# A change to a kernel

A Trainium2 kernel in raw Bass. Each change is traced through the code before it is run; then its result is given, and at the end why.

## The inputs

From the reference program:

~~~python
D_MODEL = 1024
BATCH = 1
SEQ = 256
DEPTH = 2
N_MIXERS = 2
MIX_WIDTH = D_MODEL
MEM_TOKENS = 256
MEM_HEADS = 4
MEM_WIDTH = MIX_WIDTH // 4
MEM_HEAD_DIM = MEM_WIDTH // MEM_HEADS
MAIN_WIDTH = MIX_WIDTH - MEM_WIDTH
ML_HEADS = 4
ML_HEAD_DIM = MAIN_WIDTH // ML_HEADS
ML_CHUNK = 64
CONV_WIDTH = 4
MLA_HEADS = 6
MLA_NOPE = 128
MLA_ROPE = 64
MLA_QK = MLA_NOPE + MLA_ROPE
MLA_V = MAIN_WIDTH // MLA_HEADS
Q_LORA = 384
KV_LORA = 128
ROPE_THETA = 10000.0
Q_BLOCK = 128
D_FF = 3584
N_EXPERTS = 8
TOP_K = 2
EPS = 1e-6
ML_IN = 4 * MAIN_WIDTH + 2 * ML_HEADS + MEM_WIDTH
MLA_IN = Q_LORA + KV_LORA + MLA_ROPE + MEM_WIDTH
kernel_name = "hybrid_mlstm_mla_memory_moe"
_drawn_inputs = setup_inputs
def setup_inputs(seed: int = 0) -> dict:
    key = jax.random.key(seed)
    ks = iter(jax.random.split(key, 48))
    f32 = jnp.float32
    nrm = lambda shape, fan_in: jax.random.normal(next(ks), shape, f32) * fan_in ** -0.5
    gain = lambda n: 1.0 + 0.02 * jax.random.normal(next(ks), (n,), f32)
    x = jax.random.normal(next(ks), (BATCH, SEQ, D_MODEL), f32)
    mem = jax.random.normal(next(ks), (BATCH, MEM_TOKENS, D_MODEL), f32)
    offset = jax.random.randint(next(ks), (BATCH, 1), 0, 1024, dtype=jnp.int32)
    positions = offset + jnp.arange(SEQ, dtype=jnp.int32)[None, :]
    return {
        "x": x, "mem": mem, "positions": positions,
        "mem_norm": gain(D_MODEL), "w_mem_kv": nrm((D_MODEL, 2 * MEM_WIDTH), D_MODEL),
        "ln_mix0": gain(D_MODEL), "w_in0": nrm((D_MODEL, ML_IN), D_MODEL),
        "conv_w0": nrm((CONV_WIDTH, 2 * MAIN_WIDTH), CONV_WIDTH),
        "b_i0": 0.1 * jax.random.normal(next(ks), (ML_HEADS,), f32),
        "b_f0": 3.0 + 0.1 * jax.random.normal(next(ks), (ML_HEADS,), f32),
        "h_norm0": gain(ML_HEAD_DIM), "mq_norm0": gain(MEM_HEAD_DIM), "mk_norm0": gain(MEM_HEAD_DIM),
        "w_out0": nrm((MIX_WIDTH, D_MODEL), MIX_WIDTH),
        "ln_ffn0": gain(D_MODEL), "w_gate0": nrm((D_MODEL, D_FF), D_MODEL),
        "w_up0": nrm((D_MODEL, D_FF), D_MODEL), "w_down0": nrm((D_FF, D_MODEL), D_FF),
        "ln_mix1": gain(D_MODEL), "w_in1": nrm((D_MODEL, MLA_IN), D_MODEL),
        "cq_norm1": gain(Q_LORA), "ckv_norm1": gain(KV_LORA),
        "w_uq1": nrm((Q_LORA, MLA_HEADS * MLA_QK), Q_LORA),
        "w_ukv1": nrm((KV_LORA, MLA_HEADS * (MLA_NOPE + MLA_V)), KV_LORA),
        "q_norm1": gain(MLA_QK), "k_norm1": gain(MLA_QK),
        "mq_norm1": gain(MEM_HEAD_DIM), "mk_norm1": gain(MEM_HEAD_DIM),
        "w_out1": nrm((MIX_WIDTH, D_MODEL), MIX_WIDTH),
        "ln_ffn1": gain(D_MODEL), "w_router1": nrm((D_MODEL, N_EXPERTS), D_MODEL),
        "we_gate1": nrm((N_EXPERTS, D_MODEL, D_FF), D_MODEL),
        "we_up1": nrm((N_EXPERTS, D_MODEL, D_FF), D_MODEL),
        "we_down1": nrm((N_EXPERTS, D_FF, D_MODEL), D_FF),
    }
def setup_inputs(seed=0):
    import zlib
    import numpy as np
    out = dict(_drawn_inputs(seed))
    spreads = {}
    factors = {'mem_norm': 3.296,
     'b_i0': 64.0,
     'mq_norm0': 8.0,
     'mk_norm0': 4.388,
     'ln_mix1': 3.004,
     'cq_norm1': 4.691,
     'ckv_norm1': 3.122,
     'q_norm1': 2.763,
     'k_norm1': 4.873,
     'mq_norm1': 8.0,
     'mk_norm1': 8.0,
     'ln_ffn1': 4.959}
    for name, (base, spread) in spreads.items():
        noise = np.random.default_rng([zlib.crc32(name.encode()), seed]).standard_normal(out[name].shape)
        drawn = base * np.exp(spread * noise) if base else spread * noise
        out[name] = __import__('jax').numpy.asarray(drawn.astype(out[name].dtype))
    for name, factor in factors.items():
        out[name] = (out[name] * factor).astype(out[name].dtype)
    return out
~~~

## The kernel

This version passes the check below. Parts that the changes do not touch are left out, as marked.

~~~python
from contextlib import ExitStack
import concourse.bass as bass
from concourse import mybir
F32 = mybir.dt.float32
F32R = mybir.dt.float32r
I32 = mybir.dt.int32
ALU = mybir.AluOpType
ACT = mybir.ActivationFunctionType
AX = mybir.AxisListType.X
P = 128
EPS = 1e-6
ROPE_THETA = 10000.0
# ... lines 13 to 19 left out
RAW_SLOTS = 6
# ... lines 21 to 31 left out
):
    _, S, D = x.shape
    TB = S // P
    KD = D // P
# ... lines 36 to 51 left out
    NE = w_router1.shape[1]
    FF = w_gate0.shape[1]
    FC = 512
    NF = FF // FC
    FB = FC // P
    NU_MAX = 3
    UNITS = NE + NU_MAX
    assert (S, D, MD, LD, AH, QL) == (256, 1024, 64, 192, 6, 384) and FF % FC == 0
    with ExitStack() as ctx:
        sem_of = {}
        def sem(name):
            if name not in sem_of:
                sem_of[name] = ctx.enter_context(nc.semaphore(name))
            return sem_of[name]
        def sb(name, shape, dt=F32, scope=ctx):
            return scope.enter_context(nc.sbuf_tensor(name, shape, dt))
        B = [ctx.enter_context(nc.psum_tensor(f"bank{i}", [P, 512], F32)) for i in range(8)]
# ... lines 69 to 74 left out
        xr = sb("xr", [P, TB, D])
        ident = sb("ident", [P, P])
        ones = sb("ones", [P, P])
        upto = sb("upto", [P, 2, P])
        before = sb("before", [P, P])
        negmask = sb("negmask", [P, 3, P])
# ... lines 81 to 86 stand in the diff
        convw = sb("convw", [P, TAPS * QKB])
        hnorm_bc = sb("hnorm_bc", [P, LD])
        qrope_bc = sb("qrope_bc", [P, ROPE])
        krope_bc = sb("krope_bc", [P, ROPE])
# ... lines 91 to 98 stand in the diff
        stat = sb("stat", [P, 5, 40])
        kmT = sb("kmT", [P, 2, S])
        vm = sb("vm", [P, TB, MEMW])
        small = sb("small", [P, 64])
        msmall = sb("msmall", [P, 4, TB * MH])
        rows, at = {}, 0
# ... lines 105 to 109 left out
        G = {name: a for name, (a, _) in rows.items()}
        y = xr
        qmT = sb("qmT", [P, 2, S])
        part = ExitStack()
# ... lines 114 to 125 left out
        part = ExitStack()
# ... lines 127 to 140 left out
        part = ExitStack()
        with part:
            aT_hi = sb("aT_hi", [P, FB, S], F32R, scope=part)
            aT_lo = sb("aT_lo", [P, FB, S], F32R, scope=part)
            silu_g = sb("silu_g", [P, FB * S], scope=part)
            act_f = sb("act_f", [P, FB * S], scope=part)
            ys_hi = sb("ys_hi", [P, D], F32R, scope=part)
# ... lines 148 to 167 stand in the diff
        x_rows = nc.dram_tensor("x_rows", [S + P, D], F32, kind="Internal").ap()
# ... lines 169 to 198 left out
        first, chunks = chunks, chunks_b
# ... lines 200 to 210 left out
        C_MOE = C_IN1 + len(chunks)
        sizes = {i: s for i, (s, _) in enumerate(first)} | {C_IN1 + i: s for i, (s, _) in enumerate(chunks)}
        straight = {i: v for i, (_, v) in enumerate(first)} | {C_IN1 + i: v for i, (_, v) in enumerate(chunks)}
        UP, DOWN = (KD // 2, FC), (2, D)
# ... lines 215 to 225 left out
        TERMS = ((0, 0), (0, 1), (1, 0))
        xT = (xT_hi, xT_lo)
        wS = (w_hi, w_lo)
        aT = (aT_hi, aT_lo)
        F = lambda ap: ap.bitcast(F32)
# ... lines 231 to 233 left out
        TILE_OUT0, TILE_IN1, TILE_OUT1 = 5, 7, 15
        tile_bank = lambda t, tb: B[4 + 2 * (t % 2) + tb]
        def copied(t):
            return t + 1 if t <= TILE_OUT0 else t
# ... lines 238 to 272 left out
                def step(c, f, last=None, more=more):
                    for w in (gate, up):
                        for j in range(2):
                            fetch(c, UP, w(j, f), more)
                            c += 1
                    if last is not None:
                        for j in range(2):
                            fetch(c, DOWN, down(j, last), more)
                            c += 1
# ... lines 282 to 317 left out
            sp.wait_ge(sem("units_known"), 1)
# ... lines 319 to 327 left out
        def _(pool):
            n = 0
            def step(ins):
                nonlocal n
                n += 1
                ins.then_inc(sem("pool_step"), 1)
# ... lines 334 to 349 left out
            pool.wait_ge(sem("pool_step"), n)
# ... lines 351 to 356 stand in the diff
            for j in range(HALF):
                freq = float(ROPE_THETA ** (-j / HALF))
                step(pool.memset(angle[:, 0, :, j:j + 1], freq))
# ... lines 360 to 367 stand in the diff
            for rows in (x_rows, h_rows):
                pool.dma_start(rows[S:S + P, :], y_out[:, :]).then_inc(sem("scattered"), 16)
            pool.wait_ge(sem("x_rows_here"), 16)
# ... lines 371 to 374 left out
            for u in range(NE - 1):
                pool.wait_ge(sem("slots_known"), u + 2)
                pool.wait_ge(sem("gather_psum"), 2 * u + 2)
                pool.indirect_dma_start(xg[:, :], None, x_rows,
                                        bass.IndirectOffsetOnAxis(ap=rows_next[:, 0:1], axis=0)).then_inc(
# ... lines 380 to 386 left out
            pool.dma_start(h[:, :, :], tokens(h_rows)).then_inc(sem("h_back"), 16)
        @block.tensor
        def _(pe):
            def mm(o, a, b, start, stop, **kw):
                return pe.matmul(o, a, b, start=start, stop=stop, skip_group_check=True, **kw)
            def transpose_rows(src, nk, bank0=0, normed=None, after=None):
                for t in range(TB):
                    if after is not None:
                        pe.wait_ge(sem(after[0]), after[1] + t + 1)
                    if normed is not None:
                        pe.wait_ge(sem("rows_normed"), normed + t + 1)
                    for k in range(0, nk, 2):
                        for kk in (k, k + 1):
                            last = pe.transpose(B[bank0 + k // 2][:, (kk - k) * S + t * P:(kk - k) * S + (t + 1) * P],
                                                src(t, kk), ident[:, :])
                        if t == TB - 1:
                            last.then_inc(sem("xT_psum"), 1)
            def keep_busy(n, bank):
                for _ in range(n):
                    pe.transpose(B[bank][:, 0:P], ident[:, :], ident[:, :])
# ... lines 407 to 431 left out
                            pe.wait_ge(sem("xT_ready"), ready + turn_order[ks[k0] // 2])
# ... lines 433 to 443 left out
                    pe.wait_ge(sem("tile_evacuated"), copied(t - 2))
# ... lines 445 to 448 left out
                pe.wait_ge(sem("tile_evacuated"), copied(t - 2))
# ... lines 450 to 467 left out
            pe.wait_ge(sem("xT_ready"), 2)
            columns(full(C_MEM, 512), 512, B[0:2], ready=0)
            pe.wait_ge(sem("xT_ready"), 6)
            proj(full(C_GM, 264), 264, ready=4)
            def gates_turned():
                pe.wait_ge(sem("tile_evacuated"), 1)
# ... lines 474 to 579 left out
            pe.wait_ge(sem("tile_evacuated"), 3)
# ... lines 581 to 592 left out
                        pe.wait_ge(sem("xT_ready"), ready + max(j + 1, 2))
# ... lines 594 to 647 left out
                pe.wait_ge(sem("tile_evacuated"), copied(TILE_IN1))
# ... lines 649 to 653 left out
            pe.wait_ge(sem("tile_evacuated"), copied(TILE_IN1 + 1))
# ... lines 655 to 664 left out
            pe.wait_ge(sem("tile_evacuated"), copied(TILE_IN1 + 7))
# ... lines 666 to 744 left out
            pe.wait_ge(sem("xT_ready"), 23)
            values(2)
            probs_turned(4)
# ... lines 748 to 786 stand in the diff
                pe.wait_ge(sem("turned"), u + 1)
                pe.wait_ge(sem("slots_known"), u + 1)
                turn(u + 1)
# ... lines 790 to 799 left out
            def e_in(c, which, more):
                for j in range(4):
                    pe.wait_ge(lo_ready, 2 * c + j + 1 + 2 * more)
                    w = [split_piece(x, c + j // 2, UP, j % 2) for x in wS]
                    for i in range(2):
                        k = 2 * j + i
                        for a, b in TERMS:
                            last = mm(B[which][:, :], xT[a][:, k, 0:P], w[b][:, i, :],
                                      start=(k == 0 and (a, b) == (0, 0)), stop=(k == KD - 1 and (a, b) == TERMS[-1]))
                    last.then_inc(piece_used, 1)
            def e_turn(n):
                pe.wait_ge(sem("eact_done"), n + 1)
# ... lines 812 to 825 left out
            def back(v):
                pe.wait_ge(sem("ys_ready"), 2 * v + 2)
                pe.wait_ge(sem("onehotT_ready"), v + 1)
                for t in range(TB):
                    for half in range(2):
                        if t:
                            pe.wait_ge(sem("h_added"), 4 * v + half + 1)
                        for n, ys in enumerate((ys_hi, ys_lo)):
# ... lines 834 to 844 stand in the diff
                def e_step(i, start):
                    c, m = C_MOE + 4, more + 6 * i
                    pe.wait_ge(sem("esilu_done"), n0 + i + 1)
# ... lines 848 to 864 left out
                    return
# ... lines 866 to 877 stand in the diff
            pe.wait_ge(sem("units_known"), 1)
# ... lines 879 to 884 stand in the diff
        def _(act):
            steps = [0]
            def step(ins):
                steps[0] += 1
                ins.then_inc(sem("act_step"), 1)
            def settle():
                act.wait_ge(sem("act_step"), steps[0])
            done = [0]
            def split_high(p, shape, more=0, lap=0):
# ... lines 894 to 898 left out
                act.activation(split_piece(w_hi, c, shape, half), raw_piece(c, shape, half), ACT.Copy).then_inc(hi_ready, 1)
# ... lines 900 to 903 left out
            def sumsq(rows_t, col, junk):
                return act.activation(junk, rows_t, ACT.Square, accum_out=stat[:, 0, col:col + 1])
            def norm_rows(halves_there):
                name, counts = halves_there
                for half in range(2):
                    for t in range(TB):
                        if half == 0:
                            act.wait_ge(sem(name), counts[t])
                        else:
                            rows_added[0] += 1
                            act.wait_ge(sem("rows_added"), rows_added[0])
                        r = slice(half * 512, (half + 1) * 512)
                        sumsq(h[:, t, r], 2 * t + half, xr[:, t, r]).then_inc(sem("sumsq_ready"), 1)
            rows_added = [0]
            def high_T(nk, base, gain, bank0=0, after=None, k0=0):
                for b in range(nk // 2):
                    act.wait_ge(sem("xT_psum"), base + b + 1)
                    if after is not None:
                        act.wait_ge(piece_used, after + b + 1)
                    for kk in range(2):
                        k = 2 * b + kk
                        ins = act.activation(xT_hi[:, k0 + k, :], B[bank0 + b][:, kk * S:(kk + 1) * S], ACT.Copy,
                                             scale=1.0 if gain is None else gains[:, gain + k:gain + k + 1])
                    ins.then_inc(sem("xT_hi_ready"), 1)
# ... lines 928 to 933 left out
                sumsq(mem_rows[t], t, flat3(xT_hi[:, :, :])[:, t * D:(t + 1) * D]).then_inc(sem("sumsq_ready"), 1)
            for t in range(TB):
                act.wait_ge(sem("x_here"), 16 * TB)
                sumsq(h[:, t, :], TB + t, xr[:, t, :]).then_inc(sem("sumsq_ready"), 1)
# ... lines 938 to 952 left out
            ins.then_inc(sem("tile_evacuated"), 1)
# ... lines 954 to 1006 left out
                ins.then_inc(sem("tile_evacuated"), 1)
# ... lines 1008 to 1011 left out
                ins.then_inc(sem("tile_evacuated"), 1)
# ... lines 1013 to 1040 left out
            norm_rows(("tile_evacuated", (copied(TILE_OUT0),) * TB))
# ... lines 1042 to 1088 left out
            ins.then_inc(sem("tile_evacuated"), 1)
            act.wait_ge(sem("tile_evacuated"), copied(TILE_IN1))
# ... lines 1091 to 1102 left out
            ins.then_inc(sem("tile_evacuated"), 1)
# ... lines 1104 to 1113 left out
                ins.then_inc(sem("tile_evacuated"), 1)
                act.wait_ge(sem("tile_evacuated"), copied(TILE_IN1 + 2 + t))
# ... lines 1116 to 1128 left out
                ins.then_inc(sem("tile_evacuated"), 1)
                act.wait_ge(sem("tile_evacuated"), copied(TILE_IN1 + 5 + t))
# ... lines 1131 to 1140 left out
            def turned(dst, src, n, **kw):
# ... lines 1142 to 1156 left out
            def probs_turned(hd):
                act.wait_ge(sem("pT_psum"), hd + 1)
                act.activation(pT[:, hd, :], B[4 + hd % 4][:, 0:384], ACT.Copy).then_inc(sem("pT_ready"), 1)
# ... lines 1160 to 1182 left out
            high_T(2, 24, None, bank0=3, k0=2)
            splits_to(2 * C_OUT1 + 5)
# ... lines 1185 to 1195 stand in the diff
                    for kk in range(4):
                        k = 4 * b + kk
                        ins = act.activation(xT_hi[:, k, 0:P], B[b][:, kk * P:(kk + 1) * P], ACT.Copy,
                                             scale=gains[:, G["ffn1"] + k:G["ffn1"] + k + 1])
                    ins.then_inc(sem("gather_hi"), 1)
            def e_silu(c, more, n):
# ... lines 1202 to 1215 stand in the diff
                    split_high(p0 + j, UP, more, lap)
                e_silu(C_MOE + 2, more, None)
                for j in (6, 7):
                    split_high(p0 + j, UP, more, lap)
                for j in range(8, 12):
                    split_high(p0 + j, UP, more, lap)
# ... lines 1222 to 1240 left out
                if last:
                    act.wait_ge(sem("rows_turned"), u - (NE - 1) + 1)
                    act.activation(onehotT[:, :], B[3][:, 0:S], ACT.Copy).then_inc(sem("onehotT_ready"), 1)
                act.wait_ge(piece_used, 2 * (C_MOE + FFN_CHUNKS + more))
                if not last:
                    act.wait_ge(sem("scattered"), 16 * u + 32)
                for half in range(2):
                    act.activation((ys_hi if last else y_out)[:, half * 512:(half + 1) * 512], B[4 + half][:, :], ACT.Copy,
                                   scale=gslot[:, 0:1]).then_inc(sem("ys_hi" if last else "y_scaled"), 1)
                if not last:
# ... lines 1251 to 1256 stand in the diff
            unit(NE - 1, last=True)
            act.wait_ge(sem("units_known"), 1)
            for j in range(NU_MAX):
                n_over = act.value_load(unit_i[0:1, 3:4], min_val=0, max_val=NU_MAX)
                with act.If(n_over > j):
                    for i in range(4):
                        split_high(2 * C_MOE + i, UP, FFN_CHUNKS * (NE + j), NF * (NE + j))
                    gathered(NE + j)
                    act.wait_ge(sem("ys_hi"), 2 * j + 2)
                    keep_gate(NE + j)
                    unit(NE + j, last=True)
        @block.vector
        def _(dve):
            steps = [0]
            def step(ins):
                steps[0] += 1
                ins.then_inc(sem("dve_step"), 1)
            def settle():
                dve.wait_ge(sem("dve_step"), steps[0])
            def chain(ins):
                step(ins)
                settle()
            done = [0]
            def split_low(p, shape, more=0):
                c, half = p // 2, p % 2
                dve.wait_ge(hi_ready, p + 1 + 2 * more)
                dve.tensor_tensor(split_piece(w_lo, c, shape, half), raw_piece(c, shape, half),
                                  F(split_piece(w_hi, c, shape, half)), ALU.subtract).then_inc(lo_ready, 1)
# ... lines 1285 to 1300 left out
            def norm_rows():
                sums[0] += 2 * TB
                dve.wait_ge(sem("sumsq_ready"), sums[0])
                chain(dve.tensor_reduce(stat[:, 3, 0:TB], stat[:, 0, 0:2 * TB].rearrange("p (t a) -> p t a", t=TB), AX, ALU.add))
                chain(dve.tensor_scalar(stat[:, 1, 0:TB], stat[:, 3, 0:TB], 1.0 / D, EPS, ALU.mult, ALU.add))
                rsqrt(TB)
                for t in range(TB):
                    dve.tensor_scalar(xr[:, t, :], h[:, t, :], stat[:, 4, t:t + 1], None, ALU.mult).then_inc(
                        sem("rows_normed"), 1)
            def low_T(nk, base, gain, bank0=0, k0=0):
                for b in range(nk // 2):
                    dve.wait_ge(sem("xT_hi_ready"), base + b + 1)
                    for kk in range(2):
                        k = 2 * b + kk
                        ins = dve.scalar_tensor_tensor(
                            out=xT_lo[:, k0 + k, :], in0=B[bank0 + b][:, kk * S:(kk + 1) * S],
                            scalar=1.0 if gain is None else gains[:, gain + k:gain + k + 1],
                            in1=F(xT_hi[:, k0 + k, :]), op0=ALU.mult, op1=ALU.subtract)
                    ins.then_inc(sem("xT_ready"), 1)
            for n in range(2):
                dve.wait_ge(sem("sumsq_ready"), TB * (n + 1))
                variance(TB, D, n * TB)
                rsqrt(TB, n * TB)
                for t in range(TB):
                    src, dst = (mem_rows[t], mem_rows[t]) if n == 0 else (h[:, t, :], xr[:, t, :])
                    dve.tensor_scalar(dst, src, stat[:, 4, n * TB + t:n * TB + t + 1], None, ALU.mult).then_inc(
                        sem("rows_normed"), 1)
# ... lines 1328 to 1343 left out
            dve.wait_ge(sem("tile_evacuated"), 1)
# ... lines 1345 to 1443 left out
                dve.wait_ge(sem("tile_evacuated"), 4 + t)
# ... lines 1445 to 1486 left out
            for i, shift in ((2, 0.0), (3, 0.25)):
# ... lines 1488 to 1494 left out
                                                   op0=ALU.mult, op1=ALU.add))
# ... lines 1496 to 1503 stand in the diff
                (g0, g1) = (qrope_bc[:, a * HALF:(a + 1) * HALF].unsqueeze(1).to_broadcast([P, TB, HALF]) for a in range(2))
# ... lines 1505 to 1509 left out
            def add_tile(t, c, half):
                for tb in range(TB):
# ... lines 1512 to 1518 left out
                    if half:
                        ins.then_inc(sem("rows_added"), 1)
                if not half:
                    ins.then_inc(sem("tile_evacuated"), 1)
# ... lines 1523 to 1580 left out
                        sem("rows_added" if half else "half_added"), 1)
# ... lines 1582 to 1584 left out
            dve.wait_ge(sem("sumsq_ready"), sums[0])
# ... lines 1586 to 1602 left out
            dve.wait_ge(sem("tile_evacuated"), copied(TILE_IN1 + 1))
# ... lines 1604 to 1633 left out
            dve.wait_ge(sem("tile_evacuated"), copied(TILE_IN1 + 4))
# ... lines 1635 to 1650 left out
            dve.wait_ge(sem("tile_evacuated"), copied(TILE_IN1 + 7))
# ... lines 1652 to 1703 left out
            low_T(2, 25, None, bank0=0, k0=4)
            splits_to(2 * (C_OUT1 + 3) + 1)
# ... lines 1706 to 1786 stand in the diff
                    for kk in range(4):
                        k = 4 * b + kk
                        ins = dve.scalar_tensor_tensor(
                            out=xT_lo[:, k, 0:P], in0=B[b][:, kk * P:(kk + 1) * P],
                            scalar=gains[:, G["ffn1"] + k:G["ffn1"] + k + 1], in1=F(xT_hi[:, k, 0:P]),
                            op0=ALU.mult, op1=ALU.subtract)
# ... lines 1793 to 1801 stand in the diff
                dve.scalar_tensor_tensor(out=rows_next[:, :], in0=token, scalar=-1.0, in1=no_token[:, :], op0=ALU.add,
                                         op1=ALU.add).then_inc(sem("slots_known"), 1)
            def scaled(u, v):
                dve.wait_ge(sem("turned"), u + 1)
                for half in range(2):
                    dve.wait_ge(sem("ys_hi"), 2 * v + half + 1)
                    dve.scalar_tensor_tensor(out=ys_lo[:, half * 512:(half + 1) * 512], in0=B[4 + half][:, :],
                                             scalar=gslot[:, 0:1], in1=F(ys_hi[:, half * 512:(half + 1) * 512]),
                                             op0=ALU.mult, op1=ALU.subtract).then_inc(sem("ys_ready"), 1)
# ... lines 1811 to 1816 left out
                                          h[:, t, half * 512:(half + 1) * 512], ALU.add).then_inc(sem("h_added"), 1)
# ... lines 1818 to 1824 stand in the diff
                                  F(aT_hi[:, :, 0:P]), ALU.subtract).then_inc(sem("eaT_ready"), 1)
            def unit(u, last=False):
                more, n0, p0 = FFN_CHUNKS * u, NF * u, 2 * C_MOE
# ... lines 1828 to 1856 left out
                for j in (0, 1):
                    split_low(p0 + 2 * FFN_CHUNKS + j, UP, more)
                gathered(u + 1)
# ... lines 1860 to 1870 stand in the diff
                with dve.If(n_over > j):
                    mark(NE + j)
# ... lines 1873 to 1905 left out
~~~

## The check

Each version is built for the chip and then run in the instruction-level simulator with its race detector on. The run must end, and the outputs must be finite and agree with the reference within bounds. A version can fail by a data race, a semaphore race, a deadlock, NaN or inf, wrong values, a read of memory that it has not written, or a refusal by the build. The simulator fills memory that was never written with NaN and refuses most reads of bytes that still belong to an earlier tile.

## Change 1, to the kernel above

~~~diff
--- before.py
+++ after.py
@@ -81,6 +81,7 @@
         iota = sb("iota", [P, P])
         row_no = sb("row_no", [P, TB + 1])
         earlier = sb("earlier", [P, NE, NE])
+        nth = sb("nth", [P, NU_MAX, NE])
         gain_rows = sb("gain_rows", [P, P])
         gains = sb("gains", [P, P])
         conv_rows = sb("conv_rows", [TAPS * QKB, P])
@@ -91,8 +92,7 @@
         gate_bias = sb("gate_bias", [LH, 2])
         pos_i = sb("pos_i", [P, TB], I32)
         w_router = sb("w_router", [P, KD, NE])
-        wr_hi = sb("wr_hi", [P, KD, NE], F32R)
-        wr_lo = sb("wr_lo", [P, KD, NE], F32R)
+        wr_gain = sb("wr_gain", [P, KD, NE])
         cos = sb("cos", [P, TB, HALF])
         sin = sb("sin", [P, TB, HALF])
         q_cs = sb("q_cs", [P, TB, 2, 2, HALF])
@@ -148,20 +148,21 @@
             ys_lo = sb("ys_lo", [P, D], F32R, scope=part)
             onehot = sb("onehot", [P, TB, P], F32R, scope=part)
             onehotT = sb("onehotT", [P, S], F32R, scope=part)
-            lgT = sb("lgT", [NE, S], scope=part)
             lg = sb("lg", [P, TB, NE], scope=part)
             rt = sb("rt", [P, 16, TB, NE], scope=part)
-            cmp = sb("cmp", [P, 3, TB, NE, NE], scope=part)
+            cmp = sb("cmp", [P, TB, NE, 2 * NE], scope=part)
             posc = sb("posc", [P, TB + 1, NE], scope=part)
             tab = sb("tab", [P, UNITS, 3, TB], scope=part)
-            cur = sb("cur", [P, 4, TB], scope=part)
-            over = sb("over", [P, 8, NE], scope=part)
+            cur = sb("cur", [P, 5, TB], scope=part)
+            over = sb("over", [P, 2, NE], scope=part)
+            sel = sb("sel", [P, NU_MAX, NE], scope=part)
             unit_f = sb("unit_f", [1, 4], scope=part)
             unit_i = sb("unit_i", [1, 4], I32, scope=part)
-            gslot = sb("gslot", [P, 1], scope=part)
+            gslot = sb("gslot", [P, 2], scope=part)
+            extra = sb("extra", [P, 3, NU_MAX, TB, NE], scope=part)
             xg = sb("xg", [P, D], scope=part)
             y_out = sb("y_out", [P, D], scope=part)
-            slot = sb("slot", [P, 2], scope=part)
+            slot = sb("slot", [P, 3], scope=part)
             no_token = sb("no_token", [P, 1], scope=part)
             rows_next = sb("rows_next", [P, 1], I32, scope=part)
             rows_now = sb("rows_now", [P, 1], I32, scope=part)
@@ -351,6 +352,8 @@
             step(pool.affine_select(out=negmask[:, 0:3:2, :], in_=negmask[:, 0:3:2, :], compare_op=ALU.is_ge,
                                     fill=NEG, base=0, pattern=[[0, 2], [-1, P]], channel_multiplier=1))
             fill(earlier[:, :, :], 1.0, [[1, NE], [-1, NE]], -1, 0, ALU.is_ge, 0.0)
+            for j in range(NU_MAX):
+                step(pool.memset(nth[:, j, :], float(j + 1)))
             fill(headsel[:, :, :], 0.0, [[-1, LH], [0, P]], 0, 1, ALU.not_equal, 1.0)
             step(pool.memset(vA[:, :, :, LD:LD + 2], 1.0))
             step(pool.memset(qk_in[:, :, :, 0:TAPS - 1], 0.0))
@@ -360,8 +363,8 @@
             pool.wait_ge(sem("pool_step"), n)
             pool.memset(small[:, 0:2], 0.0).then_inc(sem("consts_ready"), 1)
             tokens = lambda rows: rows[0:S, :].rearrange("(b p) d -> p b d", p=P)
-            pool.wait_ge(sem("rows_normed"), 8)
-            pool.dma_start(tokens(x_rows), xr[:, :, :]).then_inc(sem("x_rows_here"), 16)
+            pool.wait_ge(sem("rows_added"), 3 * TB)
+            pool.dma_start(tokens(x_rows), h[:, :, :]).then_inc(sem("x_rows_here"), 16)
             pool.dma_start(tokens(h_rows), h[:, :, :]).then_inc(sem("h_rows_here"), 16)
             pool.memset(y_out[:, :], 0.0).then_inc(sem("y_cleared"), 1)
             pool.wait_ge(sem("y_cleared"), 1)
@@ -748,39 +751,39 @@
             values(3)
             proj(full(C_OUT1, 512), 512, ready=22, between=last_heads, turn_order=(2, 3, 4, 1))
             proj(full(C_OUT1 + 2, 512), 512, rows_first=True)
-            transpose_rows(lambda t, k: h[:, t, k * P:(k + 1) * P], KD, after=("rows_added", 2 * TB))
-            wr = (wr_hi, wr_lo)
-            keep_busy(24, 6)
-            for k in range(KD):
-                if k % 2 == 0:
-                    pe.wait_ge(sem("xT_ready"), 26 + k // 2 + 1)
-                for a, b in TERMS:
-                    last = mm(B[4][0:NE, 0:S], wr[a][:, k, :], xT[b][:, k, :],
-                              k == 0 and (a, b) == (0, 0), k == KD - 1 and (a, b) == TERMS[-1])
-            last.then_inc(sem("logits_psum"), 1)
-            pe.wait_ge(sem("logits_copied"), 1)
+            hT = (act_f, silu_g)
             for t in range(TB):
-                last = pe.transpose(B[5][:, S + t * NE:S + (t + 1) * NE], lgT[:, t * P:(t + 1) * P], ident[0:NE, 0:NE])
-            last.then_inc(sem("logits_psum"), 1)
-            keep_busy(10, 6)
-            pe.wait_ge(sem("routed"), 1)
+                pe.wait_ge(sem("rows_added"), 2 * TB + t + 1)
+                for k in range(KD):
+                    last = pe.transpose(B[2 * t + k // 4][:, (k % 4) * P:(k % 4 + 1) * P], h[:, t, k * P:(k + 1) * P], ident[:, :])
+                    if k % 4 == 3:
+                        last.then_inc(sem("router_psum"), 1)
+            for t in range(TB):
+                pe.wait_ge(sem("router_first"), t + 1)
+                pe.wait_ge(sem("router_second"), t + 1)
+                for k in range(KD):
+                    last = mm(B[4 + t][:, 0:NE], hT[t][:, k * P:(k + 1) * P], wr_gain[:, k, :], k == 0, k == KD - 1)
+                last.then_inc(sem("logits_psum"), 1)
+            keep_busy(20, 6)
+            pe.wait_ge(sem("routed"), TB)
             mask = rt[:, 5]
             mm(B[5][:, 0:NE], before[:, :], mask[:, 0, :], True, True)
             mm(B[5][:, NE:2 * NE], ones[:, :], mask[:, 0, :], True, False)
             mm(B[5][:, NE:2 * NE], before[:, :], mask[:, 1, :], False, True)
             mm(B[5][:, 2 * NE:3 * NE], ones[:, :], mask[:, 0, :], True, False)
             mm(B[5][:, 2 * NE:3 * NE], ones[:, :], mask[:, 1, :], False, True).then_inc(sem("slots_psum"), 1)
-            def gather(u):
+            def gather(u, rows):
                 pe.wait_ge(sem("onehot_ready"), u + 1)
                 for k in range(KD):
                     for t in range(TB):
-                        last = mm(B[k // 4][:, (k % 4) * P:(k % 4 + 1) * P], xr[:, t, k * P:(k + 1) * P],
+                        last = mm(B[k // 4][:, (k % 4) * P:(k % 4 + 1) * P], rows[:, t, k * P:(k + 1) * P],
                                   F(onehot[:, t, :]), t == 0, t == TB - 1)
                     if k % 4 == 3:
                         last.then_inc(sem("gather_psum"), 1)
             def turn(u):
+                pe.wait_ge(sem("cur_ready"), u + 1)
                 for t in range(TB):
-                    last = mm(B[3][:, S:S + 2], F(onehot[:, t, :]), cur[:, 2:4, t], t == 0, t == TB - 1)
+                    last = mm(B[3][:, S:S + 3], F(onehot[:, t, :]), cur[:, 2:5, t], t == 0, t == TB - 1)
                 last.then_inc(sem("turn_psum"), 1)
             def turn_next(u):
                 pe.wait_ge(sem("onehot_ready"), u + 2)
@@ -834,11 +837,11 @@
                             last = mm(B[6 + half][:, :], onehotT[:, t * P:(t + 1) * P],
                                       ys[:, half * 512:(half + 1) * 512], n == 0, n == 1)
                         last.then_inc(sem("back_psum"), 1)
-            def start_unit(u):
-                gather(u)
-                turn(u)
+            def start_unit(u, first=False):
+                gather(u, h if first else xr)
                 pe.wait_ge(sem("gather_ready"), 2 * u + 2)
                 e_in(C_MOE, 0, FFN_CHUNKS * u)
+                turn(u)
             def unit(u, last=False):
                 more, n0 = FFN_CHUNKS * u, NF * u
                 e_in(C_MOE + 2, 1, more)
@@ -866,12 +869,8 @@
                 pe.wait_ge(sem("gather_ready"), 2 * u + 4)
                 e_in(C_MOE + FFN_CHUNKS, 0, more)
                 pe.wait_ge(sem("y_scaled"), 2 * u + 2)
-            keep_busy(12, 6)
-            gather(0)
-            turn(0)
-            keep_busy(22, 6)
-            pe.wait_ge(sem("gather_ready"), 2)
-            e_in(C_MOE, 0, 0)
+            keep_busy(6, 6)
+            start_unit(0, first=True)
             with pe.Fori(0, NE - 1) as u:
                 unit(u)
             unit(NE - 1, last=True)
@@ -879,6 +878,7 @@
             for j in range(NU_MAX):
                 n_over = pe.value_load(unit_i[0:1, 3:4], min_val=0, max_val=NU_MAX)
                 with pe.If(n_over > j):
+                    pe.wait_ge(sem("rows_kept"), TB)
                     start_unit(NE + j)
                     unit(NE + j, last=True)
         @block.scalar
@@ -1185,11 +1185,18 @@
             probs_turned(5)
             high_T(2, 25, None, bank0=0, k0=4)
             splits_to(2 * (C_MOE + 1) + 1)
-            norm_rows(("tile_evacuated", (copied(TILE_OUT1),) * TB))
-            high_T(KD, 26, G["ffn1"])
-            act.wait_ge(sem("top_diff"), 1)
-            act.activation(rt[:, 8, :, 0:1], rt[:, 7, :, 0:1], ACT.Exp).then_inc(sem("top_exp"), 1)
-            act.activation(small[:, 63:64], iota[:, 0:1], ACT.Silu)
+            act.wait_ge(sem("tile_evacuated"), copied(TILE_OUT1))
+            for t in range(TB):
+                sumsq(h[:, t, 0:512], 2 * t, xr[:, t, 0:512]).then_inc(sem("sumsq_ready"), 1)
+            for t in range(TB):
+                act.wait_ge(sem("router_psum"), 2 * t + 1)
+                act.activation((act_f, silu_g)[t][:, 0:512], B[2 * t][:, :], ACT.Copy).then_inc(sem("router_first"), 1)
+            for t in range(TB):
+                act.wait_ge(sem("rows_added"), 2 * TB + t + 1)
+                sumsq(h[:, t, 512:1024], 2 * t + 1, xr[:, t, 512:1024]).then_inc(sem("sumsq_ready"), 1)
+            act.wait_ge(sem("sumsq_ready"), 8 * TB)
+            for t in range(TB):
+                act.activation(xr[:, t, :], h[:, t, :], ACT.Copy).then_inc(sem("rows_kept"), 1)
             def gathered(u):
                 for b in range(2):
                     act.wait_ge(sem("gather_psum"), 2 * u + b + 1)
@@ -1202,14 +1209,14 @@
                 act.wait_ge(piece_used, 2 * (c + more))
                 if n is not None:
                     act.wait_ge(sem("eact_done"), n)
-                act.activation(silu_g[:, 0:FC], B[0][:, :], ACT.Silu).then_inc(sem("esilu_done"), 1)
+                act.activation(silu_g[:, 0:FC], B[0][:, :], ACT.Silu, scale=gslot[:, 1:2]).then_inc(sem("esilu_done"), 1)
             def e_high(n):
                 act.wait_ge(sem("eaT_psum"), n + 1)
                 act.activation(aT_hi[:, :, 0:P], B[2][:, :].rearrange("p (q s) -> p q s", q=FB), ACT.Copy).then_inc(
                     sem("eaT_hi"), 1)
             def keep_gate(u):
                 act.wait_ge(sem("slots_known"), u + 1)
-                act.activation(gslot[:, :], slot[:, 0:1], ACT.Copy).then_inc(sem("turned"), 1)
+                act.activation(gslot[:, :], slot[:, 0:2], ACT.Copy).then_inc(sem("turned"), 1)
             def unit(u, last=False):
                 more, lap, n0, p0 = FFN_CHUNKS * u, NF * u, NF * u, 2 * C_MOE
                 for j in (4, 5):
@@ -1251,6 +1258,9 @@
                     act.wait_ge(sem("y_scaled"), 2 * u + 2)
                     keep_gate(u + 1)
             gathered(0)
+            act.wait_ge(sem("top_diff"), 1)
+            act.activation(rt[:, 8, :, 0:1], rt[:, 7, :, 0:1], ACT.Exp).then_inc(sem("top_exp"), 1)
+            act.activation(small[:, 63:64], iota[:, 0:1], ACT.Silu)
             keep_gate(0)
             with act.Fori(0, NE - 1) as u:
                 unit(u)
@@ -1496,8 +1506,8 @@
                 if shift:
                     chain(dve.tensor_scalar(angle[:, i], angle[:, i], HALF_PI, None, ALU.add))
                 chain(dve.tensor_scalar(angle[:, i], angle[:, i], PI_BOUND, -PI_BOUND, ALU.min, ALU.max))
-            chain(dve.tensor_copy(wr_hi[:, :, :], w_router[:, :, :]))
-            dve.tensor_tensor(wr_lo[:, :, :], w_router[:, :, :], F(wr_hi[:, :, :]), ALU.subtract).then_inc(
+            dve.tensor_tensor(wr_gain[:, :, :], w_router[:, :, :],
+                              gains[:, G["ffn1"]:G["ffn1"] + KD].unsqueeze(2).to_broadcast([P, KD, NE]), ALU.mult).then_inc(
                 sem("angles_ready"), 1)
             def rope_tables():
                 dve.wait_ge(sem("rope_ready"), 2)
@@ -1706,81 +1716,90 @@
             add_tile(TILE_OUT1, C_OUT1, 0)
             splits_to(2 * (C_MOE + 1) + 1)
             add_tile(TILE_OUT1 + 1, C_OUT1 + 2, 1)
+            for t in range(TB):
+                dve.wait_ge(sem("router_psum"), 2 * t + 2)
+                dve.tensor_copy((act_f, silu_g)[t][:, 512:1024], B[2 * t + 1][:, :]).then_inc(sem("router_second"), 1)
+            def route(t):
+                dve.wait_ge(sem("logits_psum"), t + 1)
+                chain(dve.tensor_copy(lg[:, t, :], B[4 + t][:, 0:NE]))
+                own = lg[:, t, :].unsqueeze(2).to_broadcast([P, NE, NE])
+                other = lg[:, t, :].unsqueeze(1).to_broadcast([P, NE, NE])
+                above, equal = cmp[:, t, :, 0:NE], cmp[:, t, :, NE:2 * NE]
+                step(dve.tensor_tensor(equal, other, own, ALU.is_equal))
+                step(dve.tensor_tensor(above, other, own, ALU.is_gt))
+                settle()
+                chain(dve.tensor_tensor(equal, equal, earlier[:, :, :], ALU.mult))
+                chain(dve.tensor_reduce(rt[:, 0, t, :], cmp[:, t], AX, ALU.add))
+                dve.tensor_scalar(rt[:, 5, t, :], rt[:, 0, t, :], 1.5, None, ALU.is_lt).then_inc(sem("routed"), 1)
+            for t in range(TB):
+                route(t)
+            step(dve.tensor_scalar(rt[:, 1], rt[:, 0], 0.0, None, ALU.is_equal))
+            step(dve.tensor_scalar(rt[:, 2], rt[:, 0], 1.0, None, ALU.is_equal))
+            settle()
+            dve.wait_ge(sem("routed"), TB)
+            dve.wait_ge(sem("slots_psum"), 1)
+            chain(dve.tensor_copy(posc[:, :, :].rearrange("p t e -> p (t e)"), B[5][:, 0:3 * NE]))
+            for t in range(TB):
+                ins = dve.tensor_scalar(onehot[:, t, :], iota[:, :], posc[:, t, 0:1], rt[:, 5, t, 0:1],
+                                        ALU.is_equal, ALU.mult)
+            ins.then_inc(sem("onehot_ready"), 1)
+            step(dve.tensor_tensor(rt[:, 3], rt[:, 1], lg[:, :, :], ALU.mult))
+            step(dve.tensor_tensor(rt[:, 4], rt[:, 2], lg[:, :, :], ALU.mult))
             sums[0] += 2 * TB
             dve.wait_ge(sem("sumsq_ready"), sums[0])
             chain(dve.tensor_reduce(stat[:, 3, 36:36 + TB], stat[:, 0, 0:2 * TB].rearrange("p (t a) -> p t a", t=TB), AX,
                                     ALU.add))
             chain(dve.tensor_scalar(stat[:, 1, 36:36 + TB], stat[:, 3, 36:36 + TB], 1.0 / D, EPS, ALU.mult, ALU.add))
             rsqrt(TB, 36)
-            low_T(KD, 26, G["ffn1"])
-            for t in range(TB):
-                dve.tensor_scalar(xr[:, t, :], h[:, t, :], stat[:, 4, 36 + t:37 + t], None, ALU.mult).then_inc(
-                    sem("rows_normed"), 1)
-            dve.wait_ge(sem("logits_psum"), 1)
-            dve.tensor_copy(lgT[:, :], B[4][0:NE, 0:S]).then_inc(sem("logits_copied"), 1)
-            dve.wait_ge(sem("logits_psum"), 2)
-            for t in range(TB):
-                step(dve.tensor_scalar(lg[:, t, :], B[5][:, S + t * NE:S + (t + 1) * NE], stat[:, 4, 36 + t:37 + t], None,
-                                       ALU.mult))
-            settle()
-            for t in range(TB):
-                own = lg[:, t, :].unsqueeze(2).to_broadcast([P, NE, NE])
-                other = lg[:, t, :].unsqueeze(1).to_broadcast([P, NE, NE])
-                step(dve.tensor_tensor(cmp[:, 0, t], other, own, ALU.is_gt))
-                step(dve.tensor_tensor(cmp[:, 1, t], other, own, ALU.is_equal))
-            settle()
-            for t in range(TB):
-                step(dve.tensor_tensor(cmp[:, 1, t], cmp[:, 1, t], earlier[:, :, :], ALU.mult))
-            settle()
-            chain(dve.tensor_tensor(cmp[:, 2], cmp[:, 0], cmp[:, 1], ALU.add))
-            chain(dve.tensor_reduce(rt[:, 0], cmp[:, 2], AX, ALU.add))
-            step(dve.tensor_scalar(rt[:, 1], rt[:, 0], 0.0, None, ALU.is_equal))
-            step(dve.tensor_scalar(rt[:, 2], rt[:, 0], 1.0, None, ALU.is_equal))
-            settle()
-            step(dve.tensor_tensor(rt[:, 3], rt[:, 1], lg[:, :, :], ALU.mult))
-            step(dve.tensor_tensor(rt[:, 4], rt[:, 2], lg[:, :, :], ALU.mult))
-            dve.tensor_tensor(rt[:, 5], rt[:, 1], rt[:, 2], ALU.add).then_inc(sem("routed"), 1)
-            settle()
+            scale = stat[:, 4, 36:36 + TB]
+            step(dve.tensor_copy(cur[:, 3, :], scale))
+            step(dve.tensor_copy(cur[:, 4, :], row_no[:, 0:TB]))
             chain(dve.tensor_tensor(rt[:, 6], rt[:, 4], rt[:, 3], ALU.subtract))
-            dve.tensor_reduce(rt[:, 7, :, 0], rt[:, 6], AX, ALU.add).then_inc(sem("top_diff"), 1)
-            dve.wait_ge(sem("top_exp"), 1)
-            chain(dve.tensor_scalar(rt[:, 9, :, 0:1], rt[:, 8, :, 0:1], 1.0, None, ALU.add))
-            chain(dve.reciprocal(rt[:, 9, :, 0:1], rt[:, 9, :, 0:1]))
-            chain(dve.tensor_tensor(rt[:, 10, :, 0:1], rt[:, 8, :, 0:1], rt[:, 9, :, 0:1], ALU.mult))
-            for t in range(TB):
-                step(dve.tensor_scalar(rt[:, 11, t, :], rt[:, 1, t, :], rt[:, 9, t, 0:1], None, ALU.mult))
-            settle()
-            for t in range(TB):
-                step(dve.scalar_tensor_tensor(out=rt[:, 12, t, :], in0=rt[:, 2, t, :], scalar=rt[:, 10, t, 0:1],
-                                              in1=rt[:, 11, t, :], op0=ALU.mult, op1=ALU.add))
-            dve.wait_ge(sem("slots_psum"), 1)
-            chain(dve.tensor_copy(posc[:, :, :].rearrange("p t e -> p (t e)"), B[5][:, 0:3 * NE]))
-            for n, src in enumerate((posc[:, 0:TB, :], rt[:, 5], rt[:, 12])):
-                step(dve.tensor_copy(tab[:, 0:NE, n, :].rearrange("p e t -> p t e"), src))
-            chain(dve.tensor_copy(cur[:, 3, :], row_no[:, 0:TB]))
+            chain(dve.tensor_reduce(rt[:, 7, :, 1], rt[:, 6], AX, ALU.add))
+            dve.tensor_tensor(rt[:, 7, :, 0], rt[:, 7, :, 1], scale, ALU.mult).then_inc(sem("top_diff"), 1)
+            def gate_weights():
+                dve.wait_ge(sem("top_exp"), 1)
+                chain(dve.tensor_scalar(rt[:, 9, :, 0:1], rt[:, 8, :, 0:1], 1.0, None, ALU.add))
+                chain(dve.reciprocal(rt[:, 9, :, 0:1], rt[:, 9, :, 0:1]))
+                chain(dve.tensor_tensor(rt[:, 10, :, 0:1], rt[:, 8, :, 0:1], rt[:, 9, :, 0:1], ALU.mult))
+                for t in range(TB):
+                    step(dve.tensor_scalar(rt[:, 11, t, :], rt[:, 1, t, :], rt[:, 9, t, 0:1], None, ALU.mult))
+                settle()
+                for t in range(TB):
+                    step(dve.scalar_tensor_tensor(out=rt[:, 12, t, :], in0=rt[:, 2, t, :], scalar=rt[:, 10, t, 0:1],
+                                                  in1=rt[:, 11, t, :], op0=ALU.mult, op1=ALU.add))
+                settle()
+                for n, src in enumerate((posc[:, 0:TB, :], rt[:, 5], rt[:, 12])):
+                    step(dve.tensor_copy(tab[:, 0:NE, n, :].rearrange("p e t -> p t e"), src))
+                settle()
+                current(0)
+            def current(u):
+                dve.tensor_copy(cur[:, 0:3, :].unsqueeze(1), tab[:, bass.ds(u, 1), :, :]).then_inc(sem("cur_ready"), 1)
             def mark(u):
-                dve.tensor_copy(cur[:, 0:3, :].unsqueeze(1), tab[:, bass.ds(u, 1), :, :]).then_inc(sem("cur_ready"), 1)
+                current(u)
                 dve.wait_ge(sem("cur_ready"), u + 1)
                 for t in range(TB):
                     ins = dve.tensor_scalar(onehot[:, t, :], iota[:, :], cur[:, 0, t:t + 1], cur[:, 1, t:t + 1],
                                             ALU.is_equal, ALU.mult)
                 ins.then_inc(sem("onehot_ready"), 1)
-            settle()
-            mark(0)
-            chain(dve.tensor_scalar(over[:, 0, :], posc[:, TB, :], float(P), None, ALU.is_gt))
-            chain(dve.tensor_tensor_scan(over[:, 1, :], ones[:, 0:NE], over[:, 0, :], 0.0, ALU.mult, ALU.add))
-            step(dve.tensor_scalar(rt[:, 13], posc[:, 0:TB, :], -float(P), None, ALU.add))
-            step(dve.tensor_copy(unit_f[:, 3:4], over[0:1, 1, NE - 1:NE]))
-            for j in range(NU_MAX):
-                chain(dve.tensor_scalar(over[:, 2, :], over[:, 1, :], float(j + 1), None, ALU.is_equal))
-                chain(dve.tensor_tensor(over[:, 2, :], over[:, 2, :], over[:, 0, :], ALU.mult))
-                sel = over[:, 2, :].unsqueeze(1).to_broadcast([P, TB, NE])
+            def extra_units():
+                chain(dve.tensor_scalar(over[:, 0, :], posc[:, TB, :], float(P), None, ALU.is_gt))
+                step(dve.tensor_scalar(rt[:, 13], posc[:, 0:TB, :], -float(P), None, ALU.add))
+                chain(dve.tensor_tensor_scan(over[:, 1, :], ones[:, 0:NE], over[:, 0, :], 0.0, ALU.mult, ALU.add))
+                step(dve.tensor_copy(unit_f[:, 3:4], over[0:1, 1, NE - 1:NE]))
+                per_unit = lambda ap: ap.unsqueeze(1).to_broadcast([P, NU_MAX, NE])
+                chain(dve.tensor_tensor(sel[:, :, :], nth[:, :, :], per_unit(over[:, 1, :]), ALU.is_equal))
+                chain(dve.tensor_tensor(sel[:, :, :], sel[:, :, :], per_unit(over[:, 0, :]), ALU.mult))
                 for n, src in enumerate((rt[:, 13], rt[:, 5], rt[:, 12])):
-                    chain(dve.tensor_tensor(rt[:, 14], src, sel, ALU.mult))
-                    chain(dve.tensor_reduce(tab[:, NE + j, n, :], rt[:, 14], AX, ALU.add))
-                chain(dve.tensor_tensor(over[:, 3, :], over[:, 2, :], iota[:, 0:NE], ALU.mult))
-                chain(dve.tensor_reduce(unit_f[:, j:j + 1], over[0:1, 3, :], AX, ALU.add))
-            dve.tensor_copy(unit_i[:, :], unit_f[:, :]).then_inc(sem("units_known"), 1)
+                    for t in range(TB):
+                        step(dve.tensor_tensor(extra[:, n, :, t, :], per_unit(src[:, t, :]), sel[:, :, :], ALU.mult))
+                settle()
+                for n in range(3):
+                    step(dve.tensor_reduce(tab[:, NE:NE + NU_MAX, n, :], extra[:, n], AX, ALU.add))
+                settle()
+                chain(dve.tensor_tensor(extra[:, 0, :, 0, :], sel[:, :, :], per_unit(iota[:, 0:NE]), ALU.mult))
+                chain(dve.tensor_reduce(unit_f[:, 0:NU_MAX], extra[0:1, 0, :, 0, :], AX, ALU.add))
+                dve.tensor_copy(unit_i[:, :], unit_f[:, :]).then_inc(sem("units_known"), 1)
             def gathered(u):
                 for b in range(2):
                     dve.wait_ge(sem("gather_hi"), 2 * u + b + 1)
@@ -1793,9 +1812,9 @@
                     ins.then_inc(sem("gather_ready"), 1)
             def slots(u):
                 dve.wait_ge(sem("turn_psum"), u + 1)
-                dve.tensor_copy(slot[:, :], B[3][:, S:S + 2]).then_inc(sem("slot_copied"), 1)
+                dve.tensor_copy(slot[:, :], B[3][:, S:S + 3]).then_inc(sem("slot_copied"), 1)
                 dve.wait_ge(sem("slot_copied"), u + 1)
-                token = slot[:, 1:2]
+                token = slot[:, 2:3]
                 dve.tensor_scalar(no_token[:, :], token, 0.0, row_no[:, TB:TB + 1], ALU.is_equal, ALU.mult).then_inc(
                     sem("no_token_ready"), 1)
                 dve.wait_ge(sem("no_token_ready"), u + 1)
@@ -1818,7 +1837,8 @@
             def e_product(c, more, n):
                 dve.wait_ge(sem("esilu_done"), n + 1)
                 dve.wait_ge(piece_used, 2 * (c + more))
-                dve.tensor_tensor(act_f[:, 0:FC], B[1][:, :], silu_g[:, 0:FC], ALU.mult).then_inc(sem("eact_done"), 1)
+                dve.scalar_tensor_tensor(out=act_f[:, 0:FC], in0=B[1][:, :], scalar=gslot[:, 1:2], in1=silu_g[:, 0:FC],
+                                         op0=ALU.mult, op1=ALU.mult).then_inc(sem("eact_done"), 1)
             def e_low(n):
                 dve.wait_ge(sem("eaT_hi"), n + 1)
                 dve.tensor_tensor(aT_lo[:, :, 0:P], B[2][:, :].rearrange("p (q s) -> p q s", q=FB),
@@ -1860,11 +1880,13 @@
                 for j in range(2, 6):
                     split_low(p0 + 2 * FFN_CHUNKS + j, UP, more)
             gathered(0)
+            gate_weights()
+            split_low(2 * C_MOE + 4, UP)
             slots(0)
-            for j in (4, 5):
-                split_low(2 * C_MOE + j, UP)
+            split_low(2 * C_MOE + 5, UP)
             with dve.Fori(0, NE - 1) as u:
                 unit(u)
+            extra_units()
             unit(NE - 1, last=True)
             for j in range(NU_MAX):
                 n_over = dve.value_load(unit_i[0:1, 3:4], min_val=0, max_val=NU_MAX)
~~~

### Trace

1. Hunks in order.
- Setup: `nth` [P,3,8] is added; `wr_hi`/`wr_lo` become `wr_gain`; `lgT` goes.
- Routing buffers: `cmp`, `over` change shape; `cur` gets 5 rows, `slot` 3 columns, `gslot` 2; `sel` and `extra` are new.
- Pool: fills `nth`; `x_rows` is now copied from `h` after `rows_added` 6.
- PE router: transposes into B[0..3] with `router_psum`; logits in B[4], B[5]; waits `router_first`, `router_second`, `routed` TB; `gather(u, rows)`; `turn` waits `cur_ready` and emits 3 columns into B[3].
- PE units: `start_unit` runs gather, e_in, turn; extra units wait `rows_kept`.
- ACT: sums of squares, router copies, `h` to `xr`; `gslot[:, 1:2]` becomes the Silu scale; Exp moves after `gathered(0)`.
- DVE: `wr_gain`, `route`, early one-hot, `gate_weights`, `extra_units`, 3-column `slots`, new `e_product`; the order before the loop is `gathered(0)`, `gate_weights()`, `split_low(+4)`, `slots(0)`, `split_low(+5)`.

2. Space. `cmp` falls from 3*2*64*4 = 1536 bytes to 2*8*16*4 = 1024; `lgT` (1024) goes; the router pair (512) becomes 256. `nth` adds 96, `sel` 96, `extra` 576. The sum shrinks, so no limit is approached.

3. Pool. Three `nth` memsets are counted by `step`, and a wait on `pool_step` n precedes `consts_ready`. Does the `x_rows` copy read a finished `h`? `add_tile` on a second half gives `rows_added` once per tb, and the PE uses base 2*TB for this layer, so 3*TB = 6 means both row tiles are in. Nothing printed writes `h` before `x_rows_here` 16.

4. Router transposes. PE t=0 waits `rows_added` 5 and writes B[0] (k 0..3), B[1] (k 4..7), giving `router_psum` 1, 2. t=1 waits 6 and gives 3, 4. ACT waits 1 and 3 for B[0], B[2]; DVE waits 2 and 4 for B[1], B[3]. The halves land in 0:512 and 512:1024 of `act_f` or `silu_g`, each FB*S = 1024 wide. PE waits both copies for each t. These buffers sit in a scope that may share bytes with the attention part; the writes follow PE transposes that stand after the projection on an in-order stream, so PE readers of the old bytes are finished.

5. Logits. `hT[t][:, k*P:(k+1)*P]` is [128 d, 128 tokens], `wr_gain[:, k, :]` [128 d, 8], output [128, 8] at B[4+t]. Tile 16 used banks 4 and 5 and was read before `rows_added` 6. PE later overwrites B[5] for slot counts only after `routed` 2, and each `routed` follows the chained copy of its logits. Those three groups finish one after another, so a new start flag does not cut an open sum.

6. Rank. `cmp[:, t]` holds above in 0:8 and equal in 8:16, and the reduction gives [P,8]. Rank below 1.5 marks the best two. Missing the row scale does not change rank, because it is one positive factor per token. The scale returns in `rt[:, 7, :, 0]` before Exp. The arithmetic agrees with the earlier form.

7. First gather. `onehot` uses `posc[:, t, 0:1]` and `rt[:, 5, t, 0:1]`, both settled; `onehot_ready` becomes 1. PE reads `h` and writes B[0], B[1], whose router readers were awaited in step 4. ACT `gathered(0)` and then DVE `gathered(0)` proceed on `gather_psum` and `gather_hi`.

8. Scale in a unit. Silu takes `scale=gslot[:, 1:2]` and the product multiplies B[1] by the same column. Column 0 of `slot` is the gate, 1 the scale, 2 the token, matching `cur[:, 2:5]`. An ACTIVATE accepts a per-partition scale. An empty slot gives scale 0, hence 0, not NaN.

9. Exp. DVE raises `top_diff` before its `gathered(0)`. ACT finishes `gathered(0)`, waits `top_diff` 1, raises `top_exp`. DVE `gate_weights()` waits `top_exp` 1, fills `tab`, and `current(0)` raises `cur_ready` to 1. No cycle so far. PE runs e_in(C_MOE, 0, 0) and then `turn(0)` on `cur_ready` 1, giving `turn_psum` 1.

10. The next DVE call is `split_low(2 * C_MOE + 4, UP)`. Who provides its high half? It executes `dve.wait_ge(hi_ready, p + 1 + 2 * more)`, with p = 2*C_MOE+4 and more = 0: it needs `hi_ready` at 2*C_MOE+5. ACT raises `hi_ready` once per `split_high`.

11. ACT's last call before the router is `splits_to(2 * (C_MOE + 1) + 1)`, whose target is piece 2*C_MOE+3. The body of `splits_to` is left out. Two printed facts fix the bound: unit 0's first e_in needs pieces 2*C_MOE..+3, and ACT's `unit` starts with `for j in (4, 5)`. With pieces 0..2*C_MOE+3 split, `hi_ready` stands at 2*C_MOE+4. The extra units agree, splitting `range(4)` before calling `unit`.

12. Between that and `unit(0)`, ACT executes the printed sums, copies, `gathered(0)`, Exp, a Silu, and `keep_gate(0)`. None splits a piece. `keep_gate(0)` begins with `act.wait_ge(sem("slots_known"), u + 1)`, thus 1. Piece +4 is split only after it, inside the loop.

13. Can `slots_known` reach 1 by another path? The printed increment is the last instruction of DVE `slots(u)`. `slots(0)` now stands after `split_low(2 * C_MOE + 4, UP)`. DVE waits for `hi_ready` 2*C_MOE+5 from ACT; ACT waits for `slots_known` 1 from DVE. VectorE is a strict FIFO stream, so `slots(0)` cannot overtake the wait. Before the change `slots(0)` came ahead of both splits, and the circle did not exist.

14. The rest. PE enters `unit(0)` and e_in(C_MOE+2, 1) needs `lo_ready` for pieces +4 on, which never comes. Pool waits `slots_known` 2. Neither frees DVE or ACT. `extra_units` comes after loop trips that DVE never reaches; its shapes ([P,3,8] products, [P,3,TB] reduction into `tab[:, NE:NE+3, n, :]`) are consistent. `rows_kept` reaches 2 on ACT before `gathered(0)`, ordering `xr` for extra units; ACT's wait for `sumsq_ready` 16 (2 + 2 + 3*4) closes the junk writes on `xr` first.

15. Weighing. No printed access before the block is unordered, and no operand looks illegal. The circular wait between DVE's `split_low(+4)` and ACT's `keep_gate(0)` holds on every schedule. The one unseen element is the exact bound of `splits_to`, which the pieces named in `unit` pin down. The forecast is a deadlock just before the first expert unit.

Verdict before the run: it deadlocks (chance of passing: 4 in 100).

### Result

The version deadlocked.

~~~text
DeadlockException: Deadlock detected!
simulate(): machine quiescent with 24 timeline(s) still parked — deadlock:
  core 0 I-3423: parked on SemWait { wait: SyncWait { sync_type: semaphore, id: 107, ant_name: Some("lo_ready"), wait_mode: sem_ge_reg, wait_value: None, wait_reg: Some("PE_tmp_3420") }, receive_overhead_ns: 29 }
  core 0 I-5928: parked on SemWait { wait: SyncWait { sync_type: semaphore, id: 125, ant_name: Some("slots_known"), wait_mode: sem_ge_imm, wait_value: Some(1), wait_reg: None }, receive_overhead_ns: 8 }
  core 0 I-789: parked on SemWait { wait: SyncWait { sync_type: semaphore, id: 125, ant_name: Some("slots_known"), wait_mode: sem_ge_imm, wait_value: Some(1), wait_reg: None }, receive_overhead_ns: 35 }
[cut]
~~~

## Trying a fix

Steps 10 to 13 found this fault: I-5928 and I-789 are both parked on `slots_known` 1, and I-3423 on `lo_ready`. `slots(0)` must precede `split_low(2 * C_MOE + 4, UP)`. The new Silu scale also needs a wait: ACT reads `gslot` soon after writing it, with no printed wait on `turned`.

~~~diff
--- before.py
+++ after.py
@@ -1218,4 +1218,5 @@
                 act.wait_ge(sem("slots_known"), u + 1)
                 act.activation(gslot[:, :], slot[:, 0:2], ACT.Copy).then_inc(sem("turned"), 1)
+                act.wait_ge(sem("turned"), u + 1)
             def unit(u, last=False):
                 more, lap, n0, p0 = FFN_CHUNKS * u, NF * u, NF * u, 2 * C_MOE
@@ -1882,6 +1883,6 @@
             gathered(0)
             gate_weights()
+            slots(0)
             split_low(2 * C_MOE + 4, UP)
-            slots(0)
             split_low(2 * C_MOE + 5, UP)
             with dve.Fori(0, NE - 1) as u:
~~~

`slots(0)` needs only `turn_psum` 1, which PE gives after pieces already split and after `cur_ready` 1. ACT then leaves `keep_gate(0)` and splits piece +4, so DVE proceeds. The wait on `turned` counts an increment already issued by ACT, so it cannot close a circle. The order of pieces stays. The remaining risk is a fault in the units that the deadlock hid, above all in left-out lines. Chance of passing: 77 in 100.

The patched version passed the check.

The run confirms that the new order ends the deadlock. It does not prove the wait on `turned`, which no run tested alone; the version was not run on a chip. The patch cures the fault and gives up the place of piece +4's low split ahead of `slots(0)`. "`slots(0)` needs only `turn_psum` 1" is false: it also waits for `slot_copied` and `no_token_ready`, which DVE raises itself. That the pieces are "already split" rests on the left-out `splits_to`.

## Why change 1 failed

An engine's waits are met in program order, so an increment placed behind a wait cannot help to satisfy that wait. Before the change, `slots(0)` stood ahead of both splits of the loop `for j in (4, 5)`, so neither split's wait could hold it back. DVE's wait on `hi_ready` is read from the code; the printed part of the message does not show it. A chip would hang as well: the Trainium skill's page "Debugging Trainium Hangs" lists an unsatisfiable set of semaphore waits among the causes of a hang.

The trace in hindsight. The forecast was right, for the right cause. Steps 10 to 13 decided it and hold. In step 14 the clause "Pool waits `slots_known` 2" is not confirmed: the printed message shows two timelines parked at 1 and none at 2, and the lines before that Pool loop are left out. Step 11 rested on the left-out body of `splits_to`; the deadlock and the passing run agree with its bound. Step 8 checked the meaning of the scale column but never asked what orders ACT's write of `gslot` before the Silu's read. The failing version prints no wait on `turned` there in ACT; the patched version has one. Whether the check would have objected without it was not run.

To carry over. When a change moves a call that raises a semaphore behind a wait on the same queue, find which engine satisfies that wait and whether its earlier instructions wait for the moved increment. Do this for the code before a loop as well as inside it.
